# A change to a kernel

A Trainium2 kernel in Tile for eight cores. Each change is traced through the code before it is run; then its result is given, and at the end why.

## The inputs

From the reference program:

~~~python
D_MODEL = 1024
BATCH = 1
SEQ = 512
DEPTH = 1
GRID_W = 64
HEAD_DIM = 64
N_Q_HEADS = 8
N_KV_HEADS = 2
Q_PER_KV = N_Q_HEADS // N_KV_HEADS
ATTN_WIDTH = N_Q_HEADS * HEAD_DIM
KV_WIDTH = N_KV_HEADS * HEAD_DIM
Q_BLOCK = 128
ROPE_THETA = 10000.0
AXIAL_DIM = HEAD_DIM // 2
SSD_D_INNER = D_MODEL
SSD_HEADDIM = 64
SSD_HEADS = SSD_D_INNER // SSD_HEADDIM
SSD_GROUPS = 2
SSD_HEADS_PER_GROUP = SSD_HEADS // SSD_GROUPS
SSD_STATE = 128
CONV_K = 5
CHUNK = 128
CONV_CH = SSD_D_INNER + 2 * SSD_GROUPS * SSD_STATE
N_BRANCH = 2
D_FF = ((8 * D_MODEL // 3 + 255) // 256) * 256
EPS = 1e-6
IN_SPLITS = (ATTN_WIDTH, KV_WIDTH, KV_WIDTH, SSD_D_INNER, CONV_CH, 2 * SSD_HEADS, N_BRANCH * D_MODEL)
D_IN_PROJ = sum(IN_SPLITS)
kernel_name = "hybrid_gqa_ssd_gated_sandwich_block"
_drawn_inputs = setup_float32
def setup_float32(seed: int = 0) -> dict:
    key = jax.random.key(0)
    ks = jax.random.split(key, 24)
    L = DEPTH
    nrm = lambda k, shape, fan_in: jax.random.normal(k, shape, jnp.float32) * fan_in ** -0.5
    gain = lambda k, shape: 1.0 + 0.05 * jax.random.normal(k, shape, jnp.float32)
    dt0 = jnp.exp(jax.random.uniform(ks[6], (2, L, SSD_HEADS), jnp.float32, math.log(1e-3), math.log(1e-1)))
    dt_bias = dt0 + jnp.log(-jnp.expm1(-dt0))
    a_log = jnp.log(jax.random.uniform(ks[7], (2, L, SSD_HEADS), jnp.float32, 1.0, 16.0))
    return {
        "x": jax.random.normal(ks[0], (BATCH, SEQ, D_MODEL), jnp.float32),
        "w_in": nrm(ks[1], (L, D_MODEL, D_IN_PROJ), D_MODEL),
        "q_norm": gain(ks[2], (L, HEAD_DIM)),
        "k_norm": gain(ks[3], (L, HEAD_DIM)),
        "conv_w": nrm(ks[4], (L, CONV_K, CONV_CH), CONV_K),
        "conv_b": 0.02 * jax.random.normal(ks[5], (L, CONV_CH), jnp.float32),
        "dt_bias_f": dt_bias[0],
        "dt_bias_b": dt_bias[1],
        "a_log_f": a_log[0],
        "a_log_b": a_log[1],
        "d_skip": 1.0 + 0.1 * jax.random.normal(ks[8], (L, SSD_HEADS), jnp.float32),
        "ssd_norm": gain(ks[9], (L, SSD_D_INNER)),
        "w_attn_proj": nrm(ks[10], (L, ATTN_WIDTH, D_MODEL), ATTN_WIDTH),
        "w_ssd_proj": nrm(ks[11], (L, SSD_D_INNER, D_MODEL), SSD_D_INNER),
        "w_out": nrm(ks[12], (L, D_MODEL, D_MODEL), D_MODEL),
        "norm1_pre": gain(ks[13], (L, D_MODEL)),
        "norm1_post": gain(ks[14], (L, D_MODEL)),
        "norm2_pre": gain(ks[15], (L, D_MODEL)),
        "norm2_post": gain(ks[16], (L, D_MODEL)),
        "w_gate_up": nrm(ks[17], (L, D_MODEL, 2 * D_FF), D_MODEL),
        "w_down": nrm(ks[18], (L, D_FF, D_MODEL), D_FF),
    }
def setup_float32(seed=0):
    import zlib
    import numpy as np
    out = dict(_drawn_inputs(seed))
    spreads = {}
    factors = {'q_norm': 8.0, 'k_norm': 8.0, 'conv_b': 2.845}
    for name, (base, spread) in spreads.items():
        noise = np.random.default_rng([zlib.crc32(name.encode()), seed]).standard_normal(out[name].shape)
        drawn = base * np.exp(spread * noise) if base else spread * noise
        out[name] = __import__('jax').numpy.asarray(drawn.astype(out[name].dtype))
    for name, factor in factors.items():
        out[name] = (out[name] * factor).astype(out[name].dtype)
    return out
def setup_inputs():
    return {k: jnp.asarray(v).astype(jnp.bfloat16) for k, v in setup_float32(0).items()}
~~~

## The kernel

This version passes the check below. Parts that the changes do not touch are left out, as marked.

~~~python
from contextlib import ExitStack
import numpy as np
import ml_dtypes
import concourse.bass as bass
from concourse import mybir
F32 = mybir.dt.float32
BF = mybir.dt.bfloat16
ALU = mybir.AluOpType
ACT = mybir.ActivationFunctionType
AX = mybir.AxisListType
GROUPS = [list(range(8))]
EPS = 1e-6
def input_shard_spec():
    return {}
def _consts():
    p = np.arange(128)
    mf = (p[:, None] <= p[None, :]).astype(float)
    mb = (p[:, None] >= p[None, :]).astype(float)
    sel = np.zeros((128, 4, 128))
    for h in range(4):
        sel[h * 3:h * 3 + 3, h, :] = 1.0
    inv = 10000.0 ** (-np.arange(0, 32, 2, dtype=np.float32) / 32)
    ang = np.zeros((128, 4, 2, 16), np.float32)
    for b in range(4):
        t = b * 128 + p
        ang[:, b, 0] = (t // 64).astype(np.float32)[:, None] * inv
        ang[:, b, 1] = (t % 64).astype(np.float32)[:, None] * inv
    cb = np.concatenate([np.eye(128), np.ones((128, 128)), mf, mb, 1e30 * (1 - mf), 1e30 * (1 - mb),
                         sel.reshape(128, 512)], axis=1)
    cf = np.concatenate([np.cos(ang).reshape(128, 128), np.sin(ang).reshape(128, 128)], axis=1).astype(np.float32)
    return cb.astype(ml_dtypes.bfloat16), cf
def kernel(tc, ins, outs):
    nc = tc.nc
    pe, dve, act, pool, sp = nc.tensor, nc.vector, nc.scalar, nc.gpsimd, nc.sync
    cb_np, cf_np = _consts()
    cb_d = nc.inline_tensor(cb_np, name="const_bf")
# ... lines 37 to 42 left out
    with (ExitStack() as stack, tc.sbuf_pool(name="sb", bufs=1) as sb, tc.psum_pool(name="ps", bufs=8) as ps,
          tc.manual_schedule(engines={mybir.EngineType.Activation, mybir.EngineType.PE,
                                      mybir.EngineType.DVE, mybir.EngineType.Pool})):
        def T(shape, dt, name, tag=None):
            return sb.tile(shape, dt, name=name, tag=tag or name)
        def P(shape=(128, 512), dt=F32, tag="bank"):
            return ps.tile(list(shape), dt, name=tag, tag=tag, bufs=6 if tag == "bank" else 2)
        def A():
            return P(tag="acc")
        rga = T([128, 8, 64], BF, "rga")
        rgs = T([128, 8, 64], BF, "rgs")
        ry = T([128, 8, 64], BF, "ry")
# ... lines 55 to 58 left out
        rout = [T([128, 8, 256], BF, f"rout{j}") for j in range(2)]
        shared = [rga, rgs, ry, ra] + hall + rpart + rout + rbc
        def tmp(name):
            return sb.tile([128, 512], F32, name=name, tag="tmp", bufs=4)
        zero = T([128, 512], BF, "zero")
        dve.memset(zero[:], 0.0)
        def warm(n):
            b = P()
            for _ in range(n):
                pe.matmul(b[:], lhsT=zero[:, 0:128], rhs=zero[:], start=True, stop=True)
# ... lines 69 to 77 left out
        cf = T([128, 256], F32, "cf")
        pool.dma_start(out=cb[:, 0:256], in_=cb_d[:, 0:256])
        gqk = T([128, 2, 64], BF, "gqk")
        pool.dma_start(out=gqk[:, 0, :], in_=ins["q_norm"][0].partition_broadcast(128))
        pool.dma_start(out=gqk[:, 1, :], in_=ins["k_norm"][0].partition_broadcast(128))
        pool.dma_start(out=cf[:], in_=cf_d[:, :])
        p4 = T([128, 2, 4], BF, "p4")
        for j, nm in ((1, "a_log"), (0, "dt_bias")):
            for k, d in enumerate(["f", "b"]):
                pool.dma_start(out=p4[:, j, 2 * k:2 * k + 2],
                               in_=ins[f"{nm}_{d}"][0, bass.ds(pid * 2, 2)].partition_broadcast(128))
        cw, cbias = ins["conv_w"][0], ins["conv_b"]
# ... lines 90 to 93 left out
        for h in range(2):
            pool.dma_start(out=dsk[h * 64:(h + 1) * 64, :],
                           in_=ins["d_skip"][0, bass.ds(pid * 2 + h, 1)].partition_broadcast(64))
        def wcols(tile, dst, off, n, eng=sp):
            eng.dma_start(out=tile[:, :, dst:dst + n],
                          in_=w_in[:, bass.ds(off, n)].rearrange("(k p) c -> p k c", p=128))
        wt = T([128, 8, 196], BF, "wt")
        wx = T([128, 8, 128], BF, "wx")
        wBC = T([128, 8, 512], BF, "wBC")
        wz = T([128, 8, 128], BF, "wz")
        wga = T([128, 8, 128], BF, "wga")
        wgs = T([128, 8, 128], BF, "wgs")
        sp.dma_start(out=pr[32:37, :], in_=cw[:, bass.ds(pid * 128, 128)])
        sp.dma_start(out=pr[37:38, :], in_=cbias[:, bass.ds(pid * 128, 128)])
# ... lines 108 to 115 left out
        for j, nm in enumerate(["norm1_post", "norm2_pre", "norm2_post", "ssd_norm"]):
            sp.dma_start(out=prn[8 * j:8 * j + 8, :], in_=ins[nm][0].rearrange("(a b) -> a b", b=128))
        wcols(wz, 0, 768 + pid * 128, 128)
        wcols(wga, 0, 3360 + pid * 128, 128)
        wcols(wgs, 0, 4384 + pid * 128, 128)
        wap = T([128, 8, 512], BF, "wap")
        wsp = T([128, 8, 1024], BF, "wsp")
# ... lines 123 to 126 left out
        xo = T([64, 1024], BF, "xo")
        def load_proj():
            for j in range(2):
                act.dma_start(out=wap[64 * j:64 * j + 64], in_=ins["w_attn_proj"][0][:, 512 * j:512 * j + 512]
                              .rearrange("(k p) c -> p k c", p=64))
            act.dma_start(out=xo[:], in_=x[bass.ds(pid * 64, 64), :])
            act.dma_start(out=wsp[:], in_=ins["w_ssd_proj"][0].rearrange("(k p) c -> p k c", p=128))
            act.dma_start(out=wo[:], in_=ins["w_out"][0].rearrange("(k p) c -> p k c", p=128))
        def load_ffn():
            wgu = ins["w_gate_up"][0]
            act.dma_start(out=wg[:], in_=wgu[:, bass.ds(pid * 352, 352)].rearrange("(k p) c -> p k c", p=128))
            act.dma_start(out=wu[:], in_=wgu[:, bass.ds(2816 + pid * 352, 352)].rearrange("(k p) c -> p k c", p=128))
            wdn = ins["w_down"][0]
            act.dma_start(out=wd[:, 0:2, :],
                          in_=wdn[bass.ds(pid * 352, 256), :].rearrange("(k p) c -> p k c", p=128))
            act.dma_start(out=wd[0:96, 2, :], in_=wdn[bass.ds(pid * 352 + 256, 96), :])
            for h in range(2):
                act.dma_start(out=gpost[64 * h:64 * h + 64, :],
                              in_=ins["norm2_post"][0][512 * h:512 * h + 512].partition_broadcast(64))
        gpost = T([128, 512], BF, "gpost")
        ident, ones, triF, triB, bigF, bigB = (cb[:, i * 128:(i + 1) * 128] for i in range(6))
        sel = cb[0:12, 768:1280].rearrange("p (h m) -> p h m", h=4)
        cosv, sinv = (cf[:, 128 * i:128 + 128 * i].rearrange("p (b a i) -> p b a i", b=4, a=2)
                      for i in range(2))
        epst = T([128, 1], F32, "epst")
        dve.memset(epst[:], EPS)
        LNEXP, SILU, EXP = "natural_log_exp_and_others", "silu_and_others", "exp_and_others"
        def rsqrt(dst, src, scale, n):
            v = sb.tile([128, 64], F32, name="rsq", tag="rsq", bufs=4)
            act.activation(v[:, 0:n], src, ACT.Ln, scale=scale, bias=epst[:])
            act.activation(dst, v[:, 0:n], ACT.Exp, scale=-0.5)
        gq = T([128, 2, 64], F32, "gq")
        pool.tensor_scalar(gq[:, 0, :], gqk[:, 0, :], 0.125, None, ALU.mult)
        pool.tensor_copy(gq[:, 1, :], gqk[:, 1, :])
        cosg = T([128, 4, 2, 64], F32, "cosg")
        sing = T([128, 4, 2, 64], F32, "sing")
        for j in range(2):
            cv, sv = (t[:, :, j, :].rearrange("p b (a h i) -> p b a h i", a=2, h=2) for t in (cosg, sing))
            gv = gq[:, j, :].rearrange("p (a h i) -> p a h i", a=2, h=2)
            for h in range(2):
                gb = [gv[:, :, q, :].unsqueeze(1).broadcast_to([128, 4, 2, 16]) for q in range(2)]
                pool.tensor_tensor(cv[:, :, :, h, :], cosv, gb[h], ALU.mult)
                pool.tensor_tensor(sv[:, :, :, h, :], sinv, gb[1 - h], ALU.mult)
        ea = T([128, 4], F32, "ea")
        ssq = T([128, 4, 2], F32, "ssq")
# ... lines 172 to 175 left out
        def squares(t):
            scr = tmp("scr")[:].bitcast(BF)
            act.activation(scr[:, 0:512], xs[t][:, 0:512], ACT.Square, accum_out=ssq[:, t, 0:1])
            dve.scalar_tensor_tensor(scr[:, 512:1024], xs[t][:, 512:1024], 1.0, xs[t][:, 512:1024],
                                     ALU.mult, ALU.mult, accum_out=ssq[:, t, 1:2])
        def scales(p):
            q = slice(2 * p, 2 * p + 2)
            dve.tensor_tensor(sst[:, q], ssq[:, q, 0], ssq[:, q, 1], ALU.add)
            rsqrt(rst[:, q], sst[:, q], 1.0 / 1024, 2)
        def diags(p):
            for t in (2 * p, 2 * p + 1):
                dve.tensor_scalar(drs[:, t, :], ident, rst[:, t:t + 1], None, ALU.mult)
        squares(0)
        squares(1)
# ... lines 190 to 193 left out
        tp2 = P((128, 40), BF)
        pe.transpose(tp2[:, 0:8], pr[0:8, :], ident[0:8, 0:8])
        dve.tensor_copy(g1[:], tp2[:, 0:8])
        xT = T([128, 8, 516], BF, "xT")
# ... lines 198 to 200 left out
        def xbank(p, k):
            return xb[4 * p + k // 2][:, (k % 2) * 256:(k % 2) * 256 + 256]
        def flip_x(p):
            for k in range(8):
                for t in range(2):
                    pe.matmul(xbank(p, k)[:, t * 128:(t + 1) * 128], lhsT=xs[2 * p + t][:, k * 128:(k + 1) * 128],
                              rhs=drs[:, 2 * p + t, :], start=True, stop=True)
        def evac_x(p, ks):
            n = slice(256 * p + 2, 256 * p + 258)
            for k in ks:
                if k % 4 < 2:
                    dve.tensor_scalar(xT[:, k, n], xbank(p, k), g1[:, k:k + 1], None, ALU.mult)
                else:
                    act.activation(xT[:, k, n], xbank(p, k), ACT.Copy, scale=g1[:, k:k + 1])
        flip_x(0)
        for _ in range(4):
# ... lines 217 to 222 left out
        flip_x(1)
        prT = T([128, 32], F32, "prT")
        tpp = tp2[:, 8:40]
        pe.transpose(tpp, pr[32:64, :], ident[32:64, 32:64])
        dve.tensor_scalar(prT[:], tpp, 0.5, None, ALU.mult)
        diagbc = T([128, 20, 128], BF, "diagbc")
        for t in range(5):
            pool.tensor_tensor(diagbc[:, 4 * t:4 * t + 4, :], ident.unsqueeze(1).broadcast_to([128, 4, 128]),
                               prT[:, 6 + 4 * t:10 + 4 * t].unsqueeze(2).broadcast_to([128, 4, 128]), ALU.mult)
        evac_x(1, range(8))
        xh = T([128, 8, 68], BF, "xh")
        dve.tensor_copy(xh[:], xT[:, :, bass.ds(pid * 64, 68)])
        act.activation(ea[:], p4[:, 1, :], ACT.Exp)
        dskf = T([128, 1], F32, "dskf")
        v1 = T([128, 4, 64], BF, "v1")
        dtr = T([128, 4, 4], F32, "dtr")
        stk = T([128, 4, 384], BF, "stk")
        qb = []
        for hb in range(2):
            bk = P()
            v = bk[:, 0:392].rearrange("p (b c) -> p b c", b=2)
            for b in range(2):
                n = (2 * hb + b) * 128 + 2
                for k in range(8):
                    pe.matmul(v[:, b, :], lhsT=xT[:, k, n:n + 128], rhs=wt[:, k, :], start=(k == 0), stop=(k == 7))
            qb.append(v)
        cc = stack.enter_context(tc.collective(replica_groups=GROUPS, shared_outs=[t[:] for t in shared], sems=16))
        A2A = "R P S F -> S P R F"
        H = []
        for hb in range(2):
            v = qb[hb]
            bs = slice(2 * hb, 2 * hb + 2)
            sq = T([128, 2, 2, 64], F32, f"sq{hb}")
            qkv = v[:, :, 0:128].rearrange("p b (j d) -> p b j d", j=2)
            act.activation(sq[:], qkv, ACT.Square)
            t1 = T([128, 2, 2, 64], F32, f"qc{hb}")
            t2 = T([128, 2, 128], F32, f"qs{hb}")
            dve.tensor_tensor(dtr[:, bs, :], v[:, :, 192:196], p4[:, 0:1, :].broadcast_to([128, 2, 4]), ALU.add)
            dve.tensor_tensor(t1[:], qkv, cosg[:, bs], ALU.mult)
            rv, ov, gv = (t.rearrange("p b (a h i) -> p b a h i", a=4, h=2)
                          for t in (v[:, :, 0:128], t2[:], sing[:, bs].rearrange("p b j d -> p b (j d)")))
            for h in range(2):
                dve.tensor_tensor(ov[:, :, :, h, :], rv[:, :, :, 1 - h, :], gv[:, :, :, h, :], ALU.mult)
            ss = T([128, 2, 2], F32, f"ss{hb}")
            dve.tensor_reduce(ss[:], sq[:], AX.X, ALU.add)
            H.append((bs, ss, t1, t2, ov))
        def proj(w, b=None):
            b = b or P()
            for k in range(8):
                pe.matmul(b[:], lhsT=w[:, k, :], rhs=xT[:, k, 2:514], start=(k == 0), stop=(k == 7))
            return b
        bcp = P((128, 272))
        bcv = bcp[:].rearrange("p (c f) -> p c f", c=4)
        for c in range(4):
            for k in range(8):
                pe.matmul(bcv[:, 2 * (c % 2) + c // 2, :], lhsT=wBC[:, k, c * 128:(c + 1) * 128], rhs=xh[:, k, :],
                          start=(k == 0), stop=(k == 7))
        dt = T([128, 4, 4], F32, "dt")
        dta = T([128, 4, 4], F32, "dta")
        lndt = T([128, 4, 4], F32, "lndt")
        adt = T([128, 4, 4], F32, "adt")
        def rstd(hb):
            rs = T([128, 2, 2], F32, f"rs{hb}")
            rsqrt(rs[:].rearrange("p b j -> p (b j)"), H[hb][1][:].rearrange("p b j -> p (b j)"), 1.0 / 64, 4)
            return rs
        def combine(hb):
            bs, ss, t1, t2, ov = H[hb]
            for h in range(2):
                dve.tensor_tensor(ov[:, :, :, h, :], t1[:].rearrange("p b j (a h i) -> p b (j a) h i", a=2, h=2)[:, :, :, h, :],
                                  ov[:, :, :, h, :], ALU.subtract if h == 0 else ALU.add)
        R_ = [rstd(0)]
        act.activation(dta[:], dtr[:], ACT.Abs)
        act.activation(dta[:], dta[:], ACT.Exp, scale=-1.0)
        act.activation(dta[:], dta[:], ACT.Ln, bias=1.0)
        combine(0)
        dve.scalar_tensor_tensor(dt[:], dtr[:], 0.0, dta[:], ALU.max, ALU.add)
        dve.tensor_scalar(lndt[:], dt[:], 1e-37, None, ALU.max)
        R_.append(rstd(1))
        act.activation(lndt[:], lndt[:], ACT.Ln)
        act.preload_act_table_set(EXP)
        ubc = T([128, 4, 68], BF, "ubc")
        dve.tensor_copy(ubc[:], bcv)
        cbc = P((128, 256))
        ccv = cbc[:].rearrange("p (c f) -> p c f", c=4)
        for c in range(4):
            for t in range(5):
                d = 2 * (c % 2) + c // 2
                pe.matmul(ccv[:, d, :], lhsT=diagbc[:, 4 * t + c, :], rhs=ubc[:, d, t:t + 64],
                          start=(t == 0), stop=(t == 4))
        def split3(eng, src, nm):
            a3 = T([128, 4, 4, 3], BF, nm)
            r = [src] + [T([128, 4, 4], F32, f"{nm}r{i}") for i in range(2)]
            for i in range(3):
                eng.tensor_copy(a3[:, :, :, i], r[i][:])
                if i < 2:
                    eng.tensor_tensor(r[i + 1][:], r[i][:], a3[:, :, :, i], ALU.subtract)
            return a3
        pool.tensor_tensor(adt[:], dt[:], ea[:].unsqueeze(1).broadcast_to([128, 4, 4]), ALU.mult)
        d3 = split3(pool, adt, "d3")
        combine(1)
        def qk_hi(hb):
            bs, ss, t1, t2, ov = H[hb]
            qf = T([128, 2, 2, 64], F32, f"qf{hb}")
            dve.tensor_tensor(qf[:], t2[:].rearrange("p b (j d) -> p b j d", j=2),
                              R_[hb][:].unsqueeze(3).broadcast_to([128, 2, 2, 64]), ALU.mult)
            sv = stk[:, bs, :].rearrange("p b (j c d) -> p b j c d", j=3, c=2)
            return sv, qf
        def hi_copies(sv, qf):
            act.activation(sv[:, :, 0:3:2, 0, :], qf[:], ACT.Copy)
            act.activation(sv[:, :, 0, 1, :], qf[:, :, 0, :], ACT.Copy)
        def qk_lo(sv, qf):
            dve.tensor_tensor(sv[:, :, 1, :, :], qf[:, :, 0:1, :].broadcast_to([128, 2, 2, 64]), sv[:, :, 0, :, :],
                              ALU.subtract)
            dve.tensor_tensor(sv[:, :, 2, 1, :], qf[:, :, 1, :], sv[:, :, 2, 0, :], ALU.subtract)
        Q = [qk_hi(0)]
        tbc = T([128, 4, 64], F32, "tbc")
        thbc = T([128, 4, 64], F32, "thbc")
        dve.tensor_tensor(tbc[:].rearrange("p (g j) f -> p g j f", g=2), ccv.rearrange("p (g j) f -> p g j f", g=2),
                          prT[:, 26:30].rearrange("p (j g) -> p g j", g=2).unsqueeze(3).broadcast_to([128, 2, 2, 64]),
                          ALU.add)
        act.activation(thbc[:], tbc[:], ACT.Tanh)
        Q.append(qk_hi(1))
        sbc = T([128, 8, 2, 64], BF, "sbc")
        sb4 = sbc[:].rearrange("p (g q) j f -> p g q (j f)", g=2)
        th_, t_ = (t[:].rearrange("p (g j) f -> p g (j f)", g=2) for t in (thbc, tbc))
        dve.scalar_tensor_tensor(sb4[:, :, 0, :], th_, 1.0, t_, ALU.add, ALU.mult)
        dve.tensor_copy(sb4[:, :, 1:4, :], sb4[:, :, 0:1, :].broadcast_to([128, 2, 3, 128]))
        inc = sum(cc.remote_dma_broadcast_einops(rbc[j][:], sbc[:, :, j, :], remote_sem=cc.sems[15], rearrange=A2A)
                  for j in range(2))
        cc.wait_inc(cc.sems[15], inc, acquire=[t[:] for t in rbc])
        for q in Q:
            hi_copies(*q)
        apos = T([128, 4, 4], F32, "apos")
        adts = T([128, 4, 4], F32, "adts")
        R = T([12, 512], BF, "R")
        abig = [T([128, 4, 128], F32, f"abig{c}", ["wx", "cosg", "sing", None][c]) for c in range(4)]
        def cumsums():
            cs = P()
            csv = cs[:, 0:48].rearrange("p (b h c) -> p b h c", b=4, h=4)
            for d, tri in ((0, triF), (1, triB)):
                h = slice(2 * d, 2 * d + 2)
                pe.matmul(csv[:, :, h, :], lhsT=tri, rhs=d3[:, :, h, :], start=True, stop=False)
                for j in range(1, 4) if d else range(3):
                    o_, n = (slice(0, j), j) if d else (slice(j + 1, 4), 3 - j)
                    pe.matmul(csv[:, o_, h, :], lhsT=ones, rhs=d3[:, j:j + 1, h, :].broadcast_to([128, n, 2, 3]),
                              start=False, stop=(j == 2 + d))
            dve.tensor_reduce(apos[:], csv, AX.X, ALU.add)
            pool.tensor_tensor(adts[:], apos[:], lndt[:], ALU.add)
            a3 = split3(pool, apos, "a3")
            return a3
        ux = T([128, 516], BF, "ux")
        pool.memset(ux[:, 0:2], 0.0)
        pool.memset(ux[:, 514:516], 0.0)
        bx = proj(wx)
        a3 = cumsums()
        for q in Q:
            qk_lo(*q)
        act.activation(ux[:, 2:514], bx[:], ACT.Copy)
        load_proj()
        diag = T([128, 5, 128], BF, "diag")
        for j in range(5):
            dve.tensor_scalar(diag[:, j, :], ident, prT[:, j:j + 1], None, ALU.mult)
        for c in (2, 0, 3, 1):
            pool.tensor_tensor(abig[c][:], (bigB if c >= 2 else bigF).unsqueeze(1).broadcast_to([128, 4, 128]),
                               adts[:, :, c].unsqueeze(2).broadcast_to([128, 4, 128]), ALU.subtract)
        pool.tensor_copy(dskf[:], dsk[:])
        ddsk = T([128, 128], BF, "ddsk")
        pool.tensor_scalar(ddsk[:], ident, dskf[:], None, ALU.mult)
        id32 = T([128, 128], F32, "id32")
        pool.tensor_copy(id32[:], ident)
        fold = T([128, 128], F32, "fold")
        pool.tensor_copy(fold[:], ident)
        for h in range(2):
            q = slice(64 * h, 64 * h + 64)
            pool.tensor_copy(fold[q, 64 - 64 * h:128 - 64 * h], ident[q, q])
        qs = [P((128, 512), BF) for _ in range(3)]
        for b in range(4):
            n = slice(b * 128, b * 128 + 128)
            pe.transpose(qs[0][:, n], stk[:, b, 0:128], ident)
            pe.transpose(qs[1][:, n], stk[:, b, 256:384], ident)
            pe.transpose(qs[2][:, n], stk[:, b, 128:256], ident)
        QQ = T([128, 512], BF, "QQ")
        KK = T([128, 512], BF, "KK")
        QL = T([128, 512], BF, "QL")
        act.activation(KK[:], qs[1][:], ACT.Copy)
        dve.tensor_copy(QQ[:], qs[0][:])
        dve.tensor_copy(QL[:], qs[2][:])
        for hb in range(2):
            act.activation(v1[:, 2 * hb:2 * hb + 2, :], qb[hb][:, :, 128:192], ACT.Copy)
        def rows(a3):
            rT = P((12, 512), BF)
            for b in range(4):
                pe.transpose(rT[:, b * 128:(b + 1) * 128], a3[:, b, :, :].rearrange("p h s -> p (h s)"), ident)
            dve.tensor_copy(R[:], rT[:])
        pbs = [None] * 4
        ptT = [None] * 4
        def score(b):
            n = slice(b * 128, b * 128 + 128)
            s = P()
            pe.matmul(s[:], lhsT=QQ[:, n], rhs=KK[:], start=True, stop=False)
            pe.matmul(s[:], lhsT=QL[:, n], rhs=KK[:], start=False, stop=True)
            negm = T([128, 1], F32, f"negm{b}")
            dve.tensor_reduce(negm[:], s[:], AX.X, ALU.max, negate=True)
            pb = T([128, 512], BF, f"pb{b}")
            psum = T([128, 1], F32, f"psum{b}")
            act.activation(pb[:], s[:], ACT.Exp, bias=negm[:], accum_out=psum[:])
            pbs[b] = pb, psum
        def soft(b):
            pb, psum = pbs[b]
            dve.reciprocal(psum[:], psum[:])
            dve.tensor_scalar(pb[:], pb[:], psum[:], None, ALU.mult)
        def flip(b):
            pt_ = P((128, 512), BF)
            for c in range(4):
                pe.transpose(pt_[:, c * 128:(c + 1) * 128], pbs[b][0][:, c * 128:(c + 1) * 128], ident)
            pT = T([128, 512], BF, f"pT{b}")
            dve.tensor_copy(pT[:], pt_[:])
            ptT[b] = pT
        def pv(b):
            for c in range(4):
                pe.matmul(o[0:64, b * 128:b * 128 + 128], lhsT=v1[:, c, :], rhs=ptT[b][:, c * 128:(c + 1) * 128],
                          start=(c == 0), stop=(c == 3))
        if True:
            score(0)
            score(1)
            score(2)
            score(3)
            xc = A()
            for tap in range(5):
                pe.matmul(xc[:], lhsT=diag[:, tap, :], rhs=ux[:, tap:tap + 512], start=(tap == 0), stop=(tap == 4))
            tx, thx = tmp("tx"), tmp("thx")
            act.activation(tx[:], xc[:], ACT.Identity, bias=prT[:, 5:6])
            act.activation(thx[:], tx[:], ACT.Tanh)
            rows(a3)
            soft(0)
            soft(1)
            CBs = []
            for b in range(4):
                s = P()
                pe.matmul(s[:], lhsT=rbc[0][:, 2 * b:2 * b + 2, :].rearrange("p r f -> p (r f)"),
                          rhs=rbc[1][:].rearrange("p r f -> p (r f)"), start=True, stop=True)
                t = T([128, 512], BF, f"CB{b}")
                if b % 2 == 1:
                    act.activation(t[:], s[:], ACT.Copy)
                else:
                    dve.tensor_copy(t[:], s[:])
                CBs.append(t)
            def decay(h):
                banks = []
                for d in (1, 0):
                    c = 2 * d + h
                    al = P()
                    pe.matmul(al[:], lhsT=sel[:, c, :], rhs=R[:], start=True, stop=True)
                    df = tmp("df")
                    dve.tensor_tensor(df[:], al[:], abig[c][:].rearrange("p b l -> p (b l)"), ALU.add)
                    banks.append((al, df))
                return banks
            banks0 = decay(0)
            xcT = T([128, 512], BF, "xcT")
            dve.scalar_tensor_tensor(xcT[:], thx[:], 1.0, tx[:], ALU.add, ALU.mult)
            soft(2)
            soft(3)
            flip(0)
            xp = P((128, 512), BF, "acc")
            for b in range(4):
                pe.transpose(xp[:, b * 128:(b + 1) * 128], xcT[:, b * 128:(b + 1) * 128], ident)
            xd = T([128, 512], BF, "xd")
            dve.tensor_copy(xd[:], xp[:])
            flip(1)
            zb = proj(wz)
            sz = T([128, 512], BF, "sz")
            y = A()
            pe.matmul(y[:], lhsT=ddsk[:], rhs=xcT[:], start=True, stop=False)
            def decays(h, banks, E):
                (bb, db), (bf, df) = banks
                ef = T([128, 512], BF, f"ef{h}", f"pb{h}")
                dg = E[:].rearrange("p (b f) -> p b f", b=4)[:, :, 0:128]
                def diagonal():
                    act.activation(dg, db[:].rearrange("p (b l) -> p b l", b=4), ACT.Exp, scale=-1.0)
                    act.activation(ef[:], df[:], ACT.Exp, scale=-1.0)
                    dve.tensor_tensor(dg, dg, ef[:].rearrange("p (b l) -> p b l", b=4), ALU.add)
                if h:
                    diagonal()
                for b in range(4):
                    n = 128 * b
                    e = E[:, 512 * b:512 * b + 512]
                    if b > 0:
                        act.activation(e[:, 0:n], bb[:, 0:n], ACT.Exp, scale=-1.0, bias=adts[:, b, 2 + h:3 + h])
                    if b < 3:
                        act.activation(e[:, n + 128:512], bf[:, n + 128:512], ACT.Exp, scale=-1.0,
                                       bias=adts[:, b, h:h + 1])
                    if b == 1 and not h:
                        diagonal()
            def mix(h, E):
                for b in range(4):
                    m = sb.tile([128, 512], BF, name="m", tag="m", bufs=4)
                    dve.tensor_tensor(m[:], E[:, 512 * b:512 * b + 512], CBs[b][:], ALU.mult)
                    pe.matmul(y[64 * h:64 * h + 64, :], lhsT=xd[:, b * 128 + h * 64:b * 128 + h * 64 + 64], rhs=m[:],
                              start=False, stop=(b == 3))
            def gate_act(i, b, dst):
                th = T([128, 512], BF, f"th{i}")
                act.activation(th[:], b[:], ACT.Tanh, scale=0.5)
                g = T([128, 8, 64], BF, f"g{i}")
                dve.tensor_scalar(g[:].rearrange("p s f -> p (s f)"), th[:], 0.5, 0.5, ALU.mult, ALU.add)
                inc = cc.remote_dma_broadcast_einops(dst[:], g[:], remote_sem=cc.sems[i], rearrange=A2A)
                cc.wait_inc(cc.sems[i], inc, acquire=[dst[:]])
            E0, E1 = (T([128, 2560], BF, f"E{h}", ("diagbc", "wBC")[h]) for h in range(2))
            decays(0, banks0, E0)
            thz = tmp("thz")
            act.activation(thz[:], zb[:], ACT.Tanh, scale=0.5)
            flip(2)
            banks1 = decay(1)
            o = A()
            pv(0)
            pv(1)
            mix(0, E0)
            flip(3)
            decays(1, banks1, E1)
            dve.scalar_tensor_tensor(sz[:], thz[:], 1.0, zb[:], ALU.add, ALU.mult)
            pv(2)
            pv(3)
            ao = T([64, 8, 64], BF, "ao")
            act.activation(ao[:].rearrange("p s f -> p (s f)"), o[0:64, :], ACT.Copy)
            inc = sum(cc.remote_dma_broadcast_einops(ra[64 * j:64 * j + 64], ao[:], remote_sem=cc.sems[2],
                                                     rearrange=A2A) for j in range(2))
            cc.wait_inc(cc.sems[2], inc, acquire=[ra[:]])
            def wide(t):
                return t[:].rearrange("p s f -> p (s f)")
            xoT = T([128, 8, 64], BF, "xoT", "pT1")
            tpx = P((128, 512), BF)
            for k in range(8):
                pe.transpose(tpx[:, k * 64:(k + 1) * 64], xo[:, k * 128:(k + 1) * 128], ident[0:64, 0:64])
            gT = T([128, 32], F32, "gT")
            gTb = T([128, 32], BF, "gTb")
            tpg = P((128, 32), BF)
            pe.transpose(tpg[:], prn[:], ident[0:32, 0:32])
            dve.tensor_copy(wide(xoT), tpx[:])
            dve.tensor_copy(gT[:], tpg[:])
            dve.tensor_copy(gTb[:], tpg[:])
            ga_ = proj(wga)
            gate_act(0, ga_, rga)
            mix(1, E1)
            aps = [None, None]
            def attn_proj():
                aps[:] = [P(), P()]
                for c in range(4):
                    for k in range(8):
                        for h in range(2):
                            p_ = slice(64 * h, 64 * h + 64)
                            pe.matmul(aps[h][:, c * 64:(c + 1) * 64], lhsT=wap[p_, k, c * 128:c * 128 + 128],
                                      rhs=ra[p_, k, :], start=(k == 0), stop=(k == 7))
            yz = T([128, 8, 64], BF, "yz", "pb3")
            dve.scalar_tensor_tensor(yz[:].rearrange("p s f -> p (s f)"), y[:], 0.5, sz[:], ALU.mult, ALU.mult)
            inc = cc.remote_dma_broadcast_einops(ry[:], yz[:], remote_sem=cc.sems[3], rearrange=A2A)
            cc.wait_inc(cc.sems[3], inc, acquire=[ry[:]])
            gs_ = proj(wgs)
            gate_act(1, gs_, rgs)
            attn_proj()
            def rsums(b, src, k):
                pe.matmul(b[:, 0:64], lhsT=ones, rhs=src[:, k, :], start=(k == 0), stop=(k == 7))
            def rstd_of(b, nm):
                rb = T([128, 64], BF, f"rstdb{nm}")
                rsqrt(rb[:], b[:, 0:64], 1.0 / 1024, 64)
                return rb[:].unsqueeze(1)
            def gain(c, h, src=None):
                c = c - 8 + 4 * h
                return (src or gT)[:, c:c + 4].unsqueeze(2).broadcast_to([128, 4, 64])
            def bank4(b):
                return b[:, 0:256].rearrange("p (s f) -> p s f", s=4)
            def bank3(b):
                return b[:].rearrange("p (s f) -> p s f", s=8)
            def half_(t, h):
                return t[:, 4 * h:4 * h + 4, :]
            def project(w, rhs, h, b=None, cs=range(4)):
                b = b or P()
                for c in cs:
                    for k in range(8):
                        pe.matmul(b[:, c * 64:(c + 1) * 64], lhsT=w[:, k, (4 * h + c) * 128:(4 * h + c) * 128 + 128],
                                  rhs=rhs[:, k, :], start=(k == 0), stop=(k == 7))
                return b
# ... lines 603 to 613 left out
            def ssd_out(q):
                b = P((128, 128))
                for c in range(2):
                    for k in range(8):
                        n = (2 * q + c) * 128
                        pe.matmul(b[:, c * 64:(c + 1) * 64], lhsT=wsp[:, k, n:n + 128], rhs=ryg[:, k, :],
                                  start=(k == 0), stop=(k == 7))
                return b
            def mixed(q, b):
                cs = slice(2 * q, 2 * q + 2)
                dve.tensor_tensor(m2[:, cs, :], b[:].rearrange("p (s f) -> p s f", s=2), gsr[:, cs, :], ALU.mult)
                dve.tensor_tensor(mx[:, cs, :], m1[:, cs, :], m2[:, cs, :], ALU.add)
            def out_proj(q):
                for c in range(8):
                    for k in (2 * q, 2 * q + 1):
                        pe.matmul(wos[c // 4][:, (c % 4) * 64:(c % 4) * 64 + 64], lhsT=wo[:, k, c * 128:(c + 1) * 128],
                                  rhs=mx[:, k, :], start=False, stop=(k == 7 and c % 4 == 3))
# ... lines 631 to 636 left out
            for h in range(2):
                dve.tensor_tensor(half_(m1, h), bank4(aps[h]), half_(rga, h), ALU.mult)
            b = P()
            for k in range(8):
# ... lines 641 to 653 left out
            s1 = T([128, 8, 64], BF, "s1", "qs1")
            wg1 = tmp("wg1")[:].rearrange("p (s f) -> p s f", s=8)
            b = A()
            for h in range(2):
# ... lines 658 to 667 left out
            for h in range(2):
                dve.tensor_tensor(half_(wg1, h), half_(wg1, h), rr, ALU.mult)
                dve.tensor_tensor(half_(x1, h), half_(wg1, h), half_(xoT, h), ALU.add)
                act.activation(half_(s2, h), half_(x1, h), ACT.Square)
                for k in range(4 * h, 4 * h + 4):
# ... lines 673 to 692 left out
            def gate_up(k, m):
                n = 128 if m < 2 else 96
                for q, w in ((0, wg), (3, wu)):
                    pe.matmul(gu[q + m][0:n, :], lhsT=w[:, k, m * 128:m * 128 + n], rhs=hall[k // 2][:, :, k % 2, :],
                              start=(k == 0), stop=(k == 7))
# ... lines 698 to 711 left out
            def down(bk, c, m):
                n = 128 if m < 2 else 96
                pe.matmul(bk[:], lhsT=wd[0:n, m, c * 128:(c + 1) * 128], rhs=fa[0:n, m, :],
                          start=(m == 0), stop=(m == 2))
# ... lines 716 to 772 left out
~~~

## The check

Each version is built for the chip and then run in the instruction-level simulator with its race detector on. The run must end, and the outputs must be finite and agree with the reference within bounds. A version can fail by a data race, a semaphore race, a deadlock, NaN or inf, wrong values, a read of memory that it has not written, or a refusal by the build. The simulator fills memory that was never written with NaN and refuses most reads of bytes that still belong to an earlier tile. Tile gives a tile its slot at its first write; tiles of one tag take their slots in the order in which the code first writes them, while other ready work may be reordered; a deadlock over slots is found when the kernel is built. The race detector takes semaphore waits and drains, with what follows from them, as order. Queue order serves between TensorE's matmuls and transposes, except in the row-tile case below; on another engine it does not order a compute instruction's write after an earlier compute instruction's read, whatever the distance. It also counts as data races, when nothing orders them, two engines on one PSUM bank and 32-partition quadrant, reads included; two matmuls from different row tiles of one tiling mode into one bank and quadrant; and two Pool instructions in which different Q7 cores both read or both write the same 16 partitions, the cores being counted from each operand's start partition. A wait on an engine's compute instruction covers its earlier compute instructions. Most reads of SBUF or PSUM bytes last written under another tensor's name are refused, padding included.

## Change 1, to the kernel above

~~~diff
--- before.py
+++ after.py
@@ -148,6 +148,8 @@
         sel = cb[0:12, 768:1280].rearrange("p (h m) -> p h m", h=4)
         cosv, sinv = (cf[:, 128 * i:128 + 128 * i].rearrange("p (b a i) -> p b a i", b=4, a=2)
                       for i in range(2))
+        mhalf = T([128, 4], F32, "mhalf")
+        dve.memset(mhalf[:], -0.5)
         epst = T([128, 1], F32, "epst")
         dve.memset(epst[:], EPS)
         LNEXP, SILU, EXP = "natural_log_exp_and_others", "silu_and_others", "exp_and_others"
@@ -156,8 +158,8 @@
             act.activation(v[:, 0:n], src, ACT.Ln, scale=scale, bias=epst[:])
             act.activation(dst, v[:, 0:n], ACT.Exp, scale=-0.5)
         gq = T([128, 2, 64], F32, "gq")
-        pool.tensor_scalar(gq[:, 0, :], gqk[:, 0, :], 0.125, None, ALU.mult)
-        pool.tensor_copy(gq[:, 1, :], gqk[:, 1, :])
+        pool.tensor_copy(gq[:, 0, :], gqk[:, 0, :])
+        pool.tensor_scalar(gq[:, 1, :], gqk[:, 1, :], 8.0, None, ALU.mult)
         cosg = T([128, 4, 2, 64], F32, "cosg")
         sing = T([128, 4, 2, 64], F32, "sing")
         for j in range(2):
@@ -226,13 +228,17 @@
         pe.transpose(tpp, pr[32:64, :], ident[32:64, 32:64])
         dve.tensor_scalar(prT[:], tpp, 0.5, None, ALU.mult)
         diagbc = T([128, 20, 128], BF, "diagbc")
-        for t in range(5):
+        for t in range(3):
             pool.tensor_tensor(diagbc[:, 4 * t:4 * t + 4, :], ident.unsqueeze(1).broadcast_to([128, 4, 128]),
                                prT[:, 6 + 4 * t:10 + 4 * t].unsqueeze(2).broadcast_to([128, 4, 128]), ALU.mult)
+        def act_diags(a, b):
+            for i in range(a, b):
+                act.activation(diagbc[:, i, :], ident, ACT.Copy, scale=prT[:, 6 + i:7 + i])
         evac_x(1, range(8))
         xh = T([128, 8, 68], BF, "xh")
         dve.tensor_copy(xh[:], xT[:, :, bass.ds(pid * 64, 68)])
         act.activation(ea[:], p4[:, 1, :], ACT.Exp)
+        act_diags(12, 15)
         dskf = T([128, 1], F32, "dskf")
         v1 = T([128, 4, 64], BF, "v1")
         dtr = T([128, 4, 4], F32, "dtr")
@@ -249,12 +255,16 @@
         cc = stack.enter_context(tc.collective(replica_groups=GROUPS, shared_outs=[t[:] for t in shared], sems=16))
         A2A = "R P S F -> S P R F"
         H = []
+        def sumsq(hb):
+            dve.tensor_reduce(H[hb][1][:], H[hb][5][:], AX.X, ALU.add)
         for hb in range(2):
             v = qb[hb]
             bs = slice(2 * hb, 2 * hb + 2)
             sq = T([128, 2, 2, 64], F32, f"sq{hb}")
             qkv = v[:, :, 0:128].rearrange("p b (j d) -> p b j d", j=2)
             act.activation(sq[:], qkv, ACT.Square)
+            if hb == 0:
+                act_diags(15, 20)
             t1 = T([128, 2, 2, 64], F32, f"qc{hb}")
             t2 = T([128, 2, 128], F32, f"qs{hb}")
             dve.tensor_tensor(dtr[:, bs, :], v[:, :, 192:196], p4[:, 0:1, :].broadcast_to([128, 2, 4]), ALU.add)
@@ -263,9 +273,9 @@
                           for t in (v[:, :, 0:128], t2[:], sing[:, bs].rearrange("p b j d -> p b (j d)")))
             for h in range(2):
                 dve.tensor_tensor(ov[:, :, :, h, :], rv[:, :, :, 1 - h, :], gv[:, :, :, h, :], ALU.mult)
-            ss = T([128, 2, 2], F32, f"ss{hb}")
-            dve.tensor_reduce(ss[:], sq[:], AX.X, ALU.add)
-            H.append((bs, ss, t1, t2, ov))
+            H.append((bs, T([128, 2, 2], F32, f"ss{hb}"), t1, t2, ov, sq))
+            if hb == 0:
+                sumsq(0)
         def proj(w, b=None):
             b = b or P()
             for k in range(8):
@@ -283,25 +293,29 @@
         adt = T([128, 4, 4], F32, "adt")
         def rstd(hb):
             rs = T([128, 2, 2], F32, f"rs{hb}")
-            rsqrt(rs[:].rearrange("p b j -> p (b j)"), H[hb][1][:].rearrange("p b j -> p (b j)"), 1.0 / 64, 4)
+            v = T([128, 2, 2], F32, f"rv{hb}")
+            pool.tensor_scalar(v[:], H[hb][1][:], 64 * EPS, None, ALU.add)
+            pool.tensor_tensor(rs[:], v[:], mhalf[:].rearrange("p (b j) -> p b j", b=2), ALU.pow)
             return rs
         def combine(hb):
-            bs, ss, t1, t2, ov = H[hb]
+            bs, ss, t1, t2, ov, sq = H[hb]
             for h in range(2):
                 dve.tensor_tensor(ov[:, :, :, h, :], t1[:].rearrange("p b j (a h i) -> p b (j a) h i", a=2, h=2)[:, :, :, h, :],
                                   ov[:, :, :, h, :], ALU.subtract if h == 0 else ALU.add)
-        R_ = [rstd(0)]
         act.activation(dta[:], dtr[:], ACT.Abs)
         act.activation(dta[:], dta[:], ACT.Exp, scale=-1.0)
         act.activation(dta[:], dta[:], ACT.Ln, bias=1.0)
-        combine(0)
         dve.scalar_tensor_tensor(dt[:], dtr[:], 0.0, dta[:], ALU.max, ALU.add)
         dve.tensor_scalar(lndt[:], dt[:], 1e-37, None, ALU.max)
-        R_.append(rstd(1))
+        ubc = T([128, 4, 68], BF, "ubc")
+        act.activation(ubc[:], bcv, ACT.Copy)
         act.activation(lndt[:], lndt[:], ACT.Ln)
         act.preload_act_table_set(EXP)
-        ubc = T([128, 4, 68], BF, "ubc")
-        dve.tensor_copy(ubc[:], bcv)
+        for hb in range(2):
+            act.activation(v1[:, 2 * hb:2 * hb + 2, :], qb[hb][:, :, 128:192], ACT.Copy)
+        R_ = [rstd(0)]
+        sumsq(1)
+        combine(0)
         cbc = P((128, 256))
         ccv = cbc[:].rearrange("p (c f) -> p c f", c=4)
         for c in range(4):
@@ -319,9 +333,9 @@
             return a3
         pool.tensor_tensor(adt[:], dt[:], ea[:].unsqueeze(1).broadcast_to([128, 4, 4]), ALU.mult)
         d3 = split3(pool, adt, "d3")
-        combine(1)
+        R_.append(rstd(1))
         def qk_hi(hb):
-            bs, ss, t1, t2, ov = H[hb]
+            bs, ss, t1, t2, ov, sq = H[hb]
             qf = T([128, 2, 2, 64], F32, f"qf{hb}")
             dve.tensor_tensor(qf[:], t2[:].rearrange("p b (j d) -> p b j d", j=2),
                               R_[hb][:].unsqueeze(3).broadcast_to([128, 2, 2, 64]), ALU.mult)
@@ -334,14 +348,14 @@
             dve.tensor_tensor(sv[:, :, 1, :, :], qf[:, :, 0:1, :].broadcast_to([128, 2, 2, 64]), sv[:, :, 0, :, :],
                               ALU.subtract)
             dve.tensor_tensor(sv[:, :, 2, 1, :], qf[:, :, 1, :], sv[:, :, 2, 0, :], ALU.subtract)
-        Q = [qk_hi(0)]
         tbc = T([128, 4, 64], F32, "tbc")
         thbc = T([128, 4, 64], F32, "thbc")
         dve.tensor_tensor(tbc[:].rearrange("p (g j) f -> p g j f", g=2), ccv.rearrange("p (g j) f -> p g j f", g=2),
                           prT[:, 26:30].rearrange("p (j g) -> p g j", g=2).unsqueeze(3).broadcast_to([128, 2, 2, 64]),
                           ALU.add)
         act.activation(thbc[:], tbc[:], ACT.Tanh)
-        Q.append(qk_hi(1))
+        combine(1)
+        Q = [qk_hi(0)]
         sbc = T([128, 8, 2, 64], BF, "sbc")
         sb4 = sbc[:].rearrange("p (g q) j f -> p g q (j f)", g=2)
         th_, t_ = (t[:].rearrange("p (g j) f -> p g (j f)", g=2) for t in (thbc, tbc))
@@ -350,6 +364,10 @@
         inc = sum(cc.remote_dma_broadcast_einops(rbc[j][:], sbc[:, :, j, :], remote_sem=cc.sems[15], rearrange=A2A)
                   for j in range(2))
         cc.wait_inc(cc.sems[15], inc, acquire=[t[:] for t in rbc])
+        Q.append(qk_hi(1))
+        diag = T([128, 5, 128], BF, "diag")
+        for j in range(5):
+            dve.tensor_scalar(diag[:, j, :], ident, prT[:, j:j + 1], None, ALU.mult)
         for q in Q:
             hi_copies(*q)
         apos = T([128, 4, 4], F32, "apos")
@@ -375,13 +393,14 @@
         pool.memset(ux[:, 514:516], 0.0)
         bx = proj(wx)
         a3 = cumsums()
+        act.activation(ux[:, 2:514], bx[:], ACT.Copy)
         for q in Q:
             qk_lo(*q)
-        act.activation(ux[:, 2:514], bx[:], ACT.Copy)
-        load_proj()
-        diag = T([128, 5, 128], BF, "diag")
-        for j in range(5):
-            dve.tensor_scalar(diag[:, j, :], ident, prT[:, j:j + 1], None, ALU.mult)
+        xc = A()
+        for tap in range(5):
+            pe.matmul(xc[:], lhsT=diag[:, tap, :], rhs=ux[:, tap:tap + 512], start=(tap == 0), stop=(tap == 4))
+        tx, thx = tmp("tx"), tmp("thx")
+        act.activation(tx[:], xc[:], ACT.Identity, bias=prT[:, 5:6])
         for c in (2, 0, 3, 1):
             pool.tensor_tensor(abig[c][:], (bigB if c >= 2 else bigF).unsqueeze(1).broadcast_to([128, 4, 128]),
                                adts[:, :, c].unsqueeze(2).broadcast_to([128, 4, 128]), ALU.subtract)
@@ -407,8 +426,8 @@
         act.activation(KK[:], qs[1][:], ACT.Copy)
         dve.tensor_copy(QQ[:], qs[0][:])
         dve.tensor_copy(QL[:], qs[2][:])
-        for hb in range(2):
-            act.activation(v1[:, 2 * hb:2 * hb + 2, :], qb[hb][:, :, 128:192], ACT.Copy)
+        act.activation(thx[:], tx[:], ACT.Tanh)
+        load_proj()
         def rows(a3):
             rT = P((12, 512), BF)
             for b in range(4):
@@ -443,19 +462,7 @@
                 pe.matmul(o[0:64, b * 128:b * 128 + 128], lhsT=v1[:, c, :], rhs=ptT[b][:, c * 128:(c + 1) * 128],
                           start=(c == 0), stop=(c == 3))
         if True:
-            score(0)
-            score(1)
-            score(2)
-            score(3)
-            xc = A()
-            for tap in range(5):
-                pe.matmul(xc[:], lhsT=diag[:, tap, :], rhs=ux[:, tap:tap + 512], start=(tap == 0), stop=(tap == 4))
-            tx, thx = tmp("tx"), tmp("thx")
-            act.activation(tx[:], xc[:], ACT.Identity, bias=prT[:, 5:6])
-            act.activation(thx[:], tx[:], ACT.Tanh)
             rows(a3)
-            soft(0)
-            soft(1)
             CBs = []
             for b in range(4):
                 s = P()
@@ -467,6 +474,10 @@
                 else:
                     dve.tensor_copy(t[:], s[:])
                 CBs.append(t)
+            score(0)
+            score(1)
+            score(2)
+            score(3)
             def decay(h):
                 banks = []
                 for d in (1, 0):
@@ -478,24 +489,26 @@
                     banks.append((al, df))
                 return banks
             banks0 = decay(0)
+            soft(0)
             xcT = T([128, 512], BF, "xcT")
             dve.scalar_tensor_tensor(xcT[:], thx[:], 1.0, tx[:], ALU.add, ALU.mult)
-            soft(2)
-            soft(3)
-            flip(0)
-            xp = P((128, 512), BF, "acc")
+            soft(1)
+            banks1 = decay(1)
+            zb = proj(wz, A())
+            xp = P((128, 512), BF)
             for b in range(4):
                 pe.transpose(xp[:, b * 128:(b + 1) * 128], xcT[:, b * 128:(b + 1) * 128], ident)
             xd = T([128, 512], BF, "xd")
             dve.tensor_copy(xd[:], xp[:])
-            flip(1)
-            zb = proj(wz)
+            flip(0)
+            soft(2)
+            soft(3)
             sz = T([128, 512], BF, "sz")
             y = A()
             pe.matmul(y[:], lhsT=ddsk[:], rhs=xcT[:], start=True, stop=False)
             def decays(h, banks, E):
                 (bb, db), (bf, df) = banks
-                ef = T([128, 512], BF, f"ef{h}", f"pb{h}")
+                ef = T([128, 512], BF, f"ef{h}", ("tbc", "thbc")[h])
                 dg = E[:].rearrange("p (b f) -> p b f", b=4)[:, :, 0:128]
                 def diagonal():
                     act.activation(dg, db[:].rearrange("p (b l) -> p b l", b=4), ACT.Exp, scale=-1.0)
@@ -530,17 +543,16 @@
             decays(0, banks0, E0)
             thz = tmp("thz")
             act.activation(thz[:], zb[:], ACT.Tanh, scale=0.5)
+            decays(1, banks1, E1)
+            ga_ = proj(wga)
+            mix(0, E0)
+            dve.scalar_tensor_tensor(sz[:], thz[:], 1.0, zb[:], ALU.add, ALU.mult)
+            flip(1)
             flip(2)
-            banks1 = decay(1)
+            flip(3)
             o = A()
-            pv(0)
-            pv(1)
-            mix(0, E0)
-            flip(3)
-            decays(1, banks1, E1)
-            dve.scalar_tensor_tensor(sz[:], thz[:], 1.0, zb[:], ALU.add, ALU.mult)
-            pv(2)
-            pv(3)
+            for b in range(4):
+                pv(b)
             ao = T([64, 8, 64], BF, "ao")
             act.activation(ao[:].rearrange("p s f -> p (s f)"), o[0:64, :], ACT.Copy)
             inc = sum(cc.remote_dma_broadcast_einops(ra[64 * j:64 * j + 64], ao[:], remote_sem=cc.sems[2],
@@ -556,12 +568,12 @@
             gTb = T([128, 32], BF, "gTb")
             tpg = P((128, 32), BF)
             pe.transpose(tpg[:], prn[:], ident[0:32, 0:32])
+            gate_act(0, ga_, rga)
+            mix(1, E1)
+            gs_ = proj(wgs)
             dve.tensor_copy(wide(xoT), tpx[:])
             dve.tensor_copy(gT[:], tpg[:])
             dve.tensor_copy(gTb[:], tpg[:])
-            ga_ = proj(wga)
-            gate_act(0, ga_, rga)
-            mix(1, E1)
             aps = [None, None]
             def attn_proj():
                 aps[:] = [P(), P()]
@@ -575,7 +587,6 @@
             dve.scalar_tensor_tensor(yz[:].rearrange("p s f -> p (s f)"), y[:], 0.5, sz[:], ALU.mult, ALU.mult)
             inc = cc.remote_dma_broadcast_einops(ry[:], yz[:], remote_sem=cc.sems[3], rearrange=A2A)
             cc.wait_inc(cc.sems[3], inc, acquire=[ry[:]])
-            gs_ = proj(wgs)
             gate_act(1, gs_, rgs)
             attn_proj()
             def rsums(b, src, k):
~~~

### Trace

1. The diff in order.
 - `mhalf` [128,4] F32, a DVE memset of -0.5.
 - `gq`: the q factor goes from 0.125 to 1, the k factor from 1 to 8, on Pool.
 - `diagbc`: Pool writes 0..11, `act_diags` writes 12..14 and 15..19.
 - `sumsq`: the reduction into `ss`; `H` entries get a sixth item.
 - `rstd`: Pool add and `ALU.pow` replace Ln/Exp; new `rv0`, `rv1`.
 - `ubc` goes to ACT, the `v1` copies move up, `combine`/`qk_hi` are reordered.
 - `diag`, `xc`, `tx` and `thx` move up, `load_proj` moves down.
 - CB products go ahead of the scores; `decay(1)` moves up; `zb` goes to tag `acc`, `xp` to `bank`.
 - `ef0`/`ef1` take tags `tbc`/`thbc`.
 - `decays(1)`, `proj(wga)`, flips, `pv`, `proj(wgs)` and the `xoT`/`gT`/`gTb` copies are reordered.

2. Do the new scales agree? The old factor was (ss/64 + EPS)^-0.5. The new one is (ss + 64·EPS)^-0.5, which is the old one divided by 8. For q, old 0.125·r and new 1·r/8 are equal; for k, r and 8·r/8 are equal. `cosg` and `sing` both come from `gq`, so both rotation terms follow. The values hold.

3. Is the Pool code legal? `H[hb][1]`, `v`, `rs` and `mhalf` are SBUF F32, so the Trainium skill's ban on GpSimd in PSUM is not touched. Shapes: `v` and `rs` are [128,2,2], and `mhalf` rearranged is [128,2,2]. All operands start at partition 0, so each core stays on its own 16 partitions. `mhalf` is filled by `dve.memset(mhalf[:], -0.5)` before use. The Trainium skill does not say whether Pool's tensor_tensor takes pow; nothing printed refuses it, and this stays a residual risk. The base is a sum of squares plus 6.4e-5, so it is positive and no NaN arises.

4. Is `ss` written before it is read? For hb=0 the tuple is appended, then `sumsq(0)` reduces `H[0][5]` (`sq`) into `H[0][1]`. `rstd(0)` is written later. `sumsq(1)` precedes `combine(0)`, and `R_.append(rstd(1))` comes after it. `qk_hi(0)` uses `R_[0]`; `qk_hi(1)` comes after `R_` has two entries. The unpacks in `combine` and `qk_hi` both take six names. Tile supplies the cross-engine waits.

5. `diagbc` coverage. Pool t=0,1,2 writes indices 0-3, 4-7, 8-11 from `prT` columns 6..17. ACT i=12 reads column 18, i=15 column 21, i=19 column 25. The bias columns 26:30 are separate. `act_diags(15, 20)` runs in the hb=0 trip, before the `cbc` matmuls, whose largest index is 4·4+3=19. All 20 blocks are written. A [128,1] scale with Copy is a form that ScalarE takes, as `evac_x` also shows.

6. Can the front part block? DVE: `dtr` for both halves, then `dt` waits for ACT's `dta`, which needs only `dtr`. ACT then does `ubc` from `bcv`, Ln, the table preload and `v1`. PE computes `cbc` from `ubc`; DVE does `tbc`; ACT does `thbc`; DVE does `combine(1)` and `qk_hi(0)`. Pool does `rstd(0)`, `adt`, `d3`, `rstd(1)`; `adt` needs `dt`, and `rstd(1)` needs `sumsq(1)`, both earlier on DVE. No instruction waits for a later one of its own queue. Tanh is listed in the exp_and_others set, so `thx` after the preload finds its table.

7. `qb` is read by ACT (`sq`, `v1`) and by DVE (`t1`, `ov`, `dtr`). Could two reads collide on one bank? Each hb is one tile, and Tile serializes two engines on the same bank within a tensor. The early `v1` copies only release the two banks sooner.

8. Slots of `acc` (2): the first writes go `xc`, `zb`, `y`, `o`. `xc` has one reader, `tx`, which ACT issues well before `y`. `zb` takes the other slot. `o` needs `zb` back: its readers are `thz` (ACT, after `decays(0)`) and `sz` (DVE, ahead of the `flip(1)` copy). Neither depends on `o`. No cycle.

9. Slots of `bank` (6) from `cs` on: `qs` takes 3, `rT` 1, the CB banks 4, each evacuated at once by DVE or ACT. Then scores take 4 and `decay(0)` takes 2: six held. `decay(1)`'s first `al` needs score 0 back, which takes `negm` (DVE, before the `df` adds) and Exp (ACT, before `decays`). Both are earlier, so it frees. After that four `al` banks are live, `xp` is the fifth and `pt_` of `flip(0)` the sixth. The `xp` copy stands before the `pT0` copy on DVE and needs only `xcT`. `ga_` then needs one of six; `xd` and `pT0` are evacuated, so one frees.

10. Later: `ga_`, pt1..pt3, `tpx`, `tpg`, `gs_`. The flips are evacuated on DVE before the gate's `g`. With pt1..pt3 gone, `ga_`, `tpx`, `tpg` and `gs_` hold at most four. `tpx` waits for the `xoT` copy after `mix(1)`'s products; these need `E1` and CB, not `tpx`. `mix(1)`'s matmuls precede `gs_` on PE and need the m tiles and `xd`, which is copied earlier. `aps` adds two, reaching six at most, and `ga_` frees with `gate_act(0)`, whose Tanh follows `ao`, whose `pv` is earlier on PE.

11. Slots of `tmp` (4): `tx`, `thx`, two `df` of `decay(0)`; then two `df` of `decay(1)` need `tx` and `thx` back. Question: is the releasing `xcT` behind them on DVE? The order is `decay(0)`, `soft(0)`, `xcT`, `soft(1)`, `decay(1)`, so `xcT` comes first. `thz` needs a `df` of `decay(0)`, read by `diagonal()` in `decays(0)`, ahead of `thz` on ACT. Closed by those lines.

12. Tags `tbc`/`thbc`: 4·64·4 = 1024 bytes, and `ef` is 512·2 = 1024. Old readers (`thbc` Tanh, `sb4`) end before `decays`. `ef` is wholly written by Exp before DVE reads it. The former tags pb0/pb1 would have been hit because `flip(1)` now follows `decays(1)`; the change of tag removes that. `yz` on pb3 comes after `flip(3)`. `xoT` on pT1 waits for `pv(1)`, which is earlier on PE and does not depend on `xoT`.

13. Values downstream. `E0` on `diagbc` and `E1` on `wBC` follow the `cbc` and `bcp` matmuls. `diagonal()` covers 640·b..640·b+127, the other Exps the rest. `y` stays open in its own bank while `zb`, `o`, `ga_` use others, so no start flag clears its bits. `xo` from the later `load_proj` is read by `tpx`, and Tile orders that. `abig0` on tag `wx` still follows `proj(wx)`. The space growth is some small tiles.

14. Weighing: the slot chains, scales and first writes all close. The riskiest new access is `decay(1)`'s `df` reuse of the `tx`/`thx` slots, closed by `xcT` ahead of it on DVE. Pool's pow, and the parts left out, remain unconfirmed. The forecast is a pass.

Verdict before the run: it passes the check (chance of passing: 82 in 100).

### Result

The version passed the check.

## Why change 1 passed

A near version deadlocked:

~~~text
concourse.bass_interp.DeadlockException: Deadlock detected!
Tile ef1_718 (needed by I-720, InstActivation from kernel.py::515) is waiting for a slot of tag 'pb1' of pool 'sb' (bufs=1); all of that tag's slots are held by pb1_633.
If the tiles on a line above must be live at the same time, raise bufs= for their tag or give some of them another tag.
Core 0, ins I-721, InstTensorTensor from kernel.py::516 deadlocked waiting for instruction I-720, InstActivation from kernel.py::515 to complete in instruction I-721
Core 0, ins I-722, InstActivation from kernel.py::525 deadlocked waiting for instruction I-720, InstActivation from kernel.py::515 to start in instruction I-722
[cut]
~~~

From that version to this one:

~~~diff
--- before.py
+++ after.py
@@ -509,5 +509,5 @@
             def decays(h, banks, E):
                 (bb, db), (bf, df) = banks
-                ef = T([128, 512], BF, f"ef{h}", f"pb{h}")
+                ef = T([128, 512], BF, f"ef{h}", ("tbc", "thbc")[h])
                 dg = E[:].rearrange("p (b f) -> p b f", b=4)[:, :, 0:128]
                 def diagonal():
~~~

The place most easily broken is the slot of `ef1`. The change moves `decays(1, banks1, E1)` ahead of `flip(1)`, and `flip(1)` is the last reader of `pb1`: its transposes take `pbs[b][0]`. What keeps it right is `ef = T([128, 512], BF, f"ef{h}", ("tbc", "thbc")[h])`. The last read of both `tbc` and `thbc` is the `scalar_tensor_tensor` into `sb4`, far earlier, and each slot has the 1024 bytes that `ef` needs.

The near version differs only in that line and kept `f"pb{h}"`. Its message says `ef1_718`, needed by I-720, waits for tag 'pb1' (bufs=1), held by `pb1_633`; I-721, a tensor_tensor, waits for I-720. By the code the ring likely runs on: the DVE products of `mix(0, E0)` stand behind I-721, PE's matmuls of `mix(0, E0)` need those products, and `flip(1)` stands behind them on PE, so `pb1` is never released.

The deciding rule, from the message and the check's text, is that a tile gets its slot at first write, once the earlier holder is released. The kernel before the change also used `f"pb{h}"`, but ran `flip(1)` before both `decays` calls. `ef0` was safe on `pb0` in both orders, since `flip(0)` precedes `decays(0, banks0, E0)`.

The trace in hindsight. The forecast was right. Step 12 decided it: it matched the new tag of `ef` with the move of `flip(1)` behind `decays(1)`, and checked the 1024 bytes.

One part of step 12 is false: "The former tags pb0/pb1 would have been hit". Only `pb1` would have been; `flip(0)` still stands before `decays(0, banks0, E0)`, and the message names only `pb1`.

The result settles, for build and simulator, the doubt in step 3 over Pool's `ALU.pow`, the space left unsummed in step 13, and the left-out parts. What a chip does with that pow is not run.

To carry over. When a reordering under `tc.manual_schedule` moves a reader behind code whose new tile shares that reader's one-slot tag, trace the old tile's last reader through the in-order queues of every engine listed there to see whether it can run before the new tile's first write.
